# Transformer layer: forgetting and stick-breaking attention, output projection, convolved gated feed-forward

A Trainium2 kernel in Tile, and a series of changes to it. Each change is traced through the code, then its result is given.

The kernel runs one transformer layer on 256 tokens of width 2048: eight forgetting-attention heads, eight stick-breaking heads, an output projection and a convolved gated feed-forward. Most weight tiles are loaded into `w_raw`, split by the scalar and vector engines into `w_hi` and `w_lo`, and multiplied in three products that accumulate in PSUM. Heads are Python generators in `heads`, advanced two at a time by `step()` between weight tiles, so that their instructions are traced among those of the projections. The last 1024 output columns of the first group use seven block products, traced by the generator `in_seven`. Buffers are tiles that share the slots of a tag; reads, writes, slot releases and a few explicit edges order the instructions.

## The inputs

The reference program's inputs, by name, type and shape:

~~~text
x: float32 [1, 256, 2048]
attn_norm: float32 [1, 2048]
w_in: float32 [1, 2048, 6152]
b_forget: float32 [1, 8]
q_norm: float32 [1, 128]
k_norm: float32 [1, 128]
out_norm_fox: float32 [1, 1024]
out_norm_sb: float32 [1, 1024]
w_out: float32 [1, 2048, 2048]
ffn_norm: float32 [1, 2048]
w_up: float32 [1, 2048, 11264]
conv_w: float32 [1, 3, 11264]
conv_b: float32 [1, 11264]
w_down: float32 [1, 5632, 2048]
~~~

## The kernel

This version passes the check below. Parts that the changes do not touch are left out, as marked.

~~~python
from collections import deque
from contextlib import ExitStack, nullcontext
from itertools import chain
import concourse.bass as bass
import concourse.tile as tile
from concourse import mybir
from concourse._compat import with_exitstack
F32 = mybir.dt.float32
F32R = mybir.dt.float32r
AF = mybir.ActivationFunctionType
ALU = mybir.AluOpType
AX = mybir.AxisListType
P = 128
D = 2048
S = 256
NT = S // P
KT = D // P
HD = 128
NH = 8
WF = NH * HD
IN_COLS = 6 * WF + NH
DFF = 5632
NFT = DFF // P
EPS = 1e-6
BIG = -1.0e30
QSCALE = HD ** -0.5
C_ID, C_ONE = (P * i for i in range(2))
C_MF = 2 * P
C_MS = C_MF + P
C_COLS = C_MF + 2 * P
AHEAD = 200
WINDOW = 2
FFN_PARTS = [(f, min(f + 8, NFT)) for f in range(0, NFT, 8)]
ORDER = "uuusususususususususususususus"
LAST_ORDER = "uususususususussss0s1ss3s2"
# ... lines 36 to 55 left out
):
# ... lines 57 to 61 left out
    const = ctx.enter_context(tc.tile_pool(name="const", bufs=1))
    big = ctx.enter_context(tc.tile_pool(name="big", bufs=1))
    small = ctx.enter_context(tc.tile_pool(name="small", bufs=4))
    psa = ctx.enter_context(tc.tile_pool(name="psa", bufs=2, space=bass.MemoryType.PSUM))
    psb = ctx.enter_context(tc.tile_pool(name="psb", bufs=2, space=bass.MemoryType.PSUM))
    def f32(t):
        return t.bitcast(F32)
    NC2 = 2 * NFT
    cs = const.tile([P, C_MF], F32, name="cs")
    prow = const.tile([50, P], F32, name="prow")
    bf = const.tile([P, NH], F32, name="bf")
    x2 = big.tile([P, NT, D], F32, name="x2", tag="x2")
    xt = [x2[:, t, :] for t in range(NT)]
    xp = xf.rearrange("(t p) d -> p t d", p=P)
    def load_x(k, n):
        nc.sync.dma_start(x2[:, :, k * P : (k + n) * P], xp[:, :, k * P : (k + n) * P])
    ident = cs[:, C_ID : C_ID + P]
    ones = cs[:, C_ONE : C_ONE + P]
    def load_parameters(masks):
        r0 = KT
        for src, n in (
            (ffn_norm, KT), (out_norm_fox, NH), (out_norm_sb, NH), (q_norm, 1), (k_norm, 1)
        ):
            nc.sync.dma_start(prow[r0 : r0 + n, :], src[0].rearrange("(n p) -> n p", p=P))
            r0 += n
        nc.sync.dma_start(cs[:, P:], cst[:, P:C_MF])
        nc.sync.dma_start(masks, cst[:, C_MF:])
        nc.sync.dma_start(bf, b_forget.to_broadcast([P, NH]))
    def rsqrt(out_, ss, scale, n):
        a = small.tile([P, n], F32, name="rs_a", tag=f"rs_a{n}")
        y = small.tile([P, n], F32, name="rs_y", tag=f"rs_y{n}")
        u = small.tile([P, n], F32, name="rs_u", tag=f"rs_u{n}")
        dve.tensor_scalar(a, ss, scale, EPS, op0=ALU.mult, op1=ALU.add)
        act.activation(y, a, AF.Ln)
        act.activation(y, y, AF.Exp, scale=-0.5)
        dve.tensor_tensor(u, a, y, op=ALU.mult)
        dve.tensor_tensor(u, u, y, op=ALU.mult)
        dve.tensor_scalar(u, u, -0.5, 1.5, op0=ALU.mult, op1=ALU.add)
        dve.tensor_tensor(out_, y, u, op=ALU.mult)
    pcol = const.tile([P, 50], F32, name="pcol")
    ga = const.tile([P, KT], F32, name="ga")
# ... lines 103 to 105 left out
    def columns(dst, rows, n):
        pp = psb.tile([P, 512], F32, name="pp", tag="t")
        nc.tensor.transpose(pp[:, :n], rows, ident[:n, :n])
        dve.tensor_copy(dst, pp[:, :n])
    hT = [None] * KT
    def new_tokens(g):
        t = big.tile([P, 4, 2, S], F32R, name=f"hT{g}", tag=f"hT{g}")
        hT[4 * g : 4 * g + 4] = [t[:, i] for i in range(4)]
    for g in range(4):
        new_tokens(g)
    def transposed_split(k, g, n=2):
        ps = psb.tile([P, 2, S], F32, name="ps_x", tag="t")
        for j in range(n):
            for t in range(NT):
                nc.tensor.transpose(
                    ps[:, j, t * P : (t + 1) * P], xt[t][:, (k + j) * P : (k + j + 1) * P], ident
                )
        for j in range(n):
            i = k + j
            act.activation(hT[i][:, 0, :], ps[:, j, :], AF.Identity, scale=g[:, i : i + 1])
        for j in range(n):
            i = k + j
            dve.scalar_tensor_tensor(
                hT[i][:, 1, :], ps[:, j, :], g[:, i : i + 1], f32(hT[i][:, 0, :]),
                op0=ALU.mult, op1=ALU.subtract,
            )
    def sums_of_squares(ss, c, tiles=range(NT)):
        for t in tiles:
            junk = late.tile([P, 512], F32, name="junk", tag="raw", bufs=4)
            act.activation(junk, xt[t][:, c * 512 : (c + 1) * 512], AF.Square, accum_out=ss[:, t, c : c + 1])
    def token_factors(ss, n, diagonal=True):
        rstd = const.tile([P, NT], F32, name=f"rstd{n}")
        ssum = small.tile([P, NT], F32, name="ssum", tag="ssum")
        dve.tensor_reduce(ssum, ss, axis=AX.X, op=ALU.add)
        rsqrt(rstd, ssum, 1.0 / D, NT)
        dg = []
        for t in range(NT if diagonal else 0):
            dg.append(small.tile([P, P], F32, name="dg", tag="dg", bufs=2))
            dve.tensor_scalar(dg[t], ident, rstd[:, t : t + 1], None, op0=ALU.mult)
        return rstd, dg
    def in_every_partition(dg, n, pool):
        R = pool.tile([P, S], F32, name=f"R{n}")
        pr = psb.tile([P, S], F32, name="pr", tag="t")
        for t in range(NT):
            nc.tensor.matmul(pr[:, t * P : (t + 1) * P], ones, dg[t], start=t == 0, stop=t == NT - 1)
        dve.tensor_copy(R, pr)
        return R
    waiting, heads = deque(), deque()
    def step():
        for g in list(waiting)[:WINDOW]:
            if next(g, g) is g:
                waiting.remove(g)
        stepped = 0
        while stepped < min(WINDOW, len(heads)):
            g = heads[stepped]
            if next(g, g) is g:
                heads.remove(g)
            else:
                stepped += 1
    def finish():
        while waiting or heads:
            step()
    def load(src):
        raw = wraw.tile([P, 2048], F32, name="w_raw", tag="w_raw")
        a, b = src.shape[1:]
        nc.sync.dma_start(raw[:, : a * b].rearrange("p (a b) -> p a b", a=a), src)
        return raw
    def split(raw, a, b):
        hi = whi.tile([P, 2048], F32R, name="w_hi", tag="w_hi")
        lo = wlo.tile([P, 2048], F32R, name="w_lo", tag="w_lo")
        n = a * b
        act.copy(hi[:, :n], raw[:, :n])
        dve.tensor_tensor(lo[:, :n], raw[:, :n], f32(hi[:, :n]), op=ALU.subtract)
        return (
            hi[:, :n].rearrange("p (a b) -> p a b", a=a),
            lo[:, :n].rearrange("p (a b) -> p a b", a=a),
        )
    def weights(src, a, b):
        with tc.high_priority(offset=AHEAD):
            return split(load(src), a, b)
    def rows_of(w, k0, n, c0, cols):
        return w[k0 * P : (k0 + n) * P, c0 : c0 + cols].rearrange("(k p) c -> p k c", p=P)
    def in_three(accs, parts, n, lhs, starts, stops, more=False):
        hi, lo = parts
        order = [(i, l, hi) for i in range(n) for l in range(2)] + [(i, 0, lo) for i in range(n)]
        for j, (i, l, r) in enumerate(order):
            for t, o in enumerate(accs):
                nc.tensor.matmul(
                    o, lhs(i, l, t), r[:, i, :], start=starts and j == 0,
                    stop=stops and j == 3 * n - 1, skip_group_check=more,
                )
    def of_half(h, part, t):
        return h[:, part, t * P : (t + 1) * P]
    def token_major(lhs, w, k0, nk, c0, cols, behind=iter(())):
        acc = psa.tile([P, NT, 512], F32, name="acc", tag="acc")
        for k in range(0, nk, 4):
            parts = weights(rows_of(w, k0 + k, 4, c0, cols), 4, cols)
            in_three(
                [acc[:, t, :cols] for t in range(NT)], parts, 4,
                lambda i, part, t: of_half(lhs(k + i), part, t), k == 0, k + 4 == nk,
            )
            step()
            next(behind, None)
        return acc
    def from_features(acc, parts, kh, n=8, low_first=False):
        hi, lo = parts
        def high(k, i, j):
            nc.tensor.matmul(
                acc[:, j, :], hi[:, i, j * P : (j + 1) * P],
                hT[k].rearrange("p a b -> p (a b)"), start=k == 0, stop=low_first and k == KT - 1,
            )
        def low(k, i, j):
            nc.tensor.matmul(
                acc[:, j, S:], lo[:, i, j * P : (j + 1) * P], hT[k][:, 0, :],
                start=False, stop=not low_first and k == KT - 1,
            )
        for i0 in range(0, 8, n):
            for product in (low, high) if low_first else (high, low):
                for i in range(i0, i0 + n):
                    for j in range(2):
                        product(8 * kh + i, i, j)
    def feature_major(w, c0, pool, tag):
        acc = pool.tile([P, 2, 512], F32, name="pu", tag=tag)
        for kh in range(2):
            from_features(acc, weights(rows_of(w, 8 * kh, 8, c0, 2 * P), 8, 2 * P), kh, low_first=kh == 1)
            step()
        return acc
    def summed(pool, acc, tag, **kw):
        t2 = pool.tile([P, 2, S], F32, name="t2", tag=tag, **kw)
        with tc.high_priority(offset=2 * AHEAD):
            act.copy(t2, acc[:, :, S:])
            dve.tensor_tensor(t2, acc[:, :, :S], t2, op=ALU.add)
        return t2
    with ExitStack() as actx:
        at = actx.enter_context(tc.tile_pool(name="at", bufs=1))
        pss = actx.enter_context(tc.tile_pool(name="pss", bufs=2, space=bass.MemoryType.PSUM))
        tmp = actx.enter_context(tc.tile_pool(name="tmp", bufs=2))
        wraw = actx.enter_context(tc.tile_pool(name="wraw", bufs=3))
        whi = actx.enter_context(tc.tile_pool(name="whi", bufs=2))
        wlo = actx.enter_context(tc.tile_pool(name="wlo", bufs=2))
        late = actx.enter_context(tc.tile_pool(name="late", bufs=1))
        def project(c0, cols):
            return token_major(lambda k: hT[k], wi, 0, KT, c0, cols)
        def scaled(dst, ps, t):
            act.activation(dst, ps, AF.Identity, scale=rstd1[:, t : t + 1])
        def to_heads(dst, rows, t, scale):
            ps = psb.tile([P, 4, P], F32, name="ps_h", tag="t")
# ... lines 253 to 260 left out
        def fox_rows(acc, dst, g, steps=2):
            rows = []
            for t in range(NT):
                raw = late.tile([P, 512], F32, name="raw", tag="raw", bufs=4)
                scaled(raw, acc[:, t, :], t)
                rows.append(raw)
            for t in range(NT):
                raw = rows[t]
                r3 = raw.rearrange("p (h d) -> p h d", h=4)
                sq = late.tile([P, 512], F32, name="sq", tag="raw", bufs=4)
                dve.tensor_tensor(sq, raw, raw, op=ALU.mult)
                ss = small.tile([P, 4], F32, name="ss", tag="ss")
                dve.tensor_reduce(ss, sq.rearrange("p (h d) -> p h d", h=4), axis=AX.X, op=ALU.add)
                r = small.tile([P, 4], F32, name="r", tag="r")
# ... lines 275 to 281 left out
        oT_fox = late.tile([P, NH, 2, S], F32R, name="oT_fox")
        oT = [oT_fox[:, h] for h in range(NH)]
        vA_rest = late.tile([P, WF], F32, name="vA_rest", tag="two_heads")
        done = []
        ssq = [late.tile([P, S], F32, name=f"ssq{i}") for i in range(2)]
        def attended(po, h, g, group):
            if len(done) == NH:
                two = late.tile([P, 2, 2, S], F32R, name="oT89", tag="two_heads")
                oT.extend([two[:, 0], two[:, 1]])
                oT.extend(late.tile([P, 2, S], F32R, name=f"oT{i}") for i in range(NH + 2, 2 * NH - 4))
# ... lines 292 to 301 left out
            else:
                sq = tmp.tile([P, S], F32, name="osq", tag="t1", bufs=3)
                act.activation(sq, po, AF.Square)
                dve.tensor_tensor(ssq[group], ssq[group], sq, op=ALU.add)
        zeros = at.tile([P, S], mybir.dt.bfloat16, name="zeros")
# ... lines 307 to 312 left out
        idle = pss.tile([P, S], F32, name="idle", tag="s")
        def keep_busy(n):
            for _ in range(n):
                nc.tensor.matmul(idle, zeros[:, :P], zeros, start=True, stop=True)
        ss1 = const.tile([P, NT, 4], F32, name="ss1")
        def opening():
            acc = psa.tile([P, NT, 512], F32, name="acc", tag="acc")
            pairs = [[(0, 1), (1, 1)]] + [[(0, 2)]] * 7
            raws, parts = [], []
            def load_w(c, which=None, queue=nc.sync):
                if c == len(raws):
                    raw = wraw.tile([P, 2048], F32, name="w_raw", tag="w_raw")
                    raws.extend([raw[:, :1024], raw[:, 1024:]])
                for i, n in [(which, 1)] if which is not None else [(0, 2)]:
                    queue.dma_start(
                        raws[c][:, i * 512 : (i + n) * 512].rearrange("p (a b) -> p a b", a=n),
                        rows_of(wi, 2 * c + i, n, 0, 512),
                    )
            def split_w(c):
                hi = whi.tile([P, 2048], F32R, name="w_hi", tag="w_hi")
                lo = wlo.tile([P, 2048], F32R, name="w_lo", tag="w_lo")
# ... lines 334 to 350 left out
            def multiply(c, i, n, high):
                hi, lo = (p[:, i : i + n] for p in parts[c])
                order = [(j, l, hi) for j in range(n) for l in range(2)] if high else [(j, 0, lo) for j in range(n)]
                for m, (j, l, r) in enumerate(order):
                    for t in range(NT):
                        nc.tensor.matmul(
                            acc[:, t, :], of_half(hT[2 * c + i + j], l, t), r[:, j, :],
                            start=high and c == i == m == 0, stop=not high and c == 7 and m == n - 1,
                        )
# ... lines 360 to 379 left out
            def behind(c):
                if c:
                    transposed_split(2 * c + 2, ga)
                split_w(c + 1)
# ... lines 384 to 404 left out
        masks = at.tile([P, 2 * P], F32, name="masks")
# ... lines 406 to 411 left out
        go_on = at.tile([P, 3 * P], F32, name="go_on")
        nc.gpsimd.memset(go_on, 1.0)
        nc.gpsimd.memset(go_on[:, P - 1 : P], 0.0)
        gq = const.tile([P, 1], F32, name="gq")
        dve.tensor_scalar(gq, g_q, QSCALE, None, op0=ALU.mult)
        low = big.tile([P, 2, 16 * P], F32R, name="low", tag="x2")
        scored = []
        def of_four(t):
            return t.rearrange("p (h s) -> p h s", h=4)
        def full_tile(name):
            return at.tile([P, 4, P], F32, name=name, tag="full", bufs=4)
        def high_tile(name):
            return at.tile([P, 4, S], F32R, name=name, tag="high", bufs=2)
        def fox_queries(half):
            hi, lo = (of_four(low[:, half, 4 * P * i : 4 * P * (i + 1)]) for i in range(2))
            return (full_tile(f"qA{half}"), None, None), (None, hi, lo)
        def fox_keys(half):
            hi, lo = high_tile(f"kA{half}"), of_four(low[:, half, 8 * P :])
            return (full_tile(f"kA{half}_0"), hi[:, :, :P], lo[:, :, :P]), (None, hi[:, :, P:], lo[:, :, P:]), (hi, lo)
        def of_parts(o, a, b, start, stop):
            for i, (j, k) in enumerate(((0, 0), (0, 1), (1, 0))):
                nc.tensor.matmul(o, a[j], b[k], start=start and i == 0, stop=stop and i == 2)
        qT0 = fox_queries(0)
        waiting.append(fox_rows(acc_q0, qT0, gq, 4))
        step()
        vA_parts = at.tile([P, 2, WF], F32R, name="vA", tag="vA")
        vA = (vA_parts[:, 0], vA_parts[:, 1], vA_rest)
        def values(dst, acc):
            hi, lo, rest = dst
            scaled(hi, acc[:, 0, :], 0)
            scaled(rest, acc[:, 1, :], 1)
            dve.scalar_tensor_tensor(
                lo, acc[:, 0, :], rstd1[:, 0:1], f32(hi), op0=ALU.mult, op1=ALU.subtract
            )
        lf = at.tile([P, NT, NH], F32, name="lf")
        for j in range(3):
            acc = project(2 * WF + 344 * j, 344)
            n = 344 if j < 2 else 336
            for t in range(NT):
                if j == 2:
                    dve.scalar_tensor_tensor(
                        lf[:, t, :], acc[:, t, 336:344], rstd1[:, t : t + 1], bf,
                        op0=ALU.mult, op1=ALU.add,
                    )
            values([v[:, 344 * j : 344 * j + n] for v in vA], acc[:, :, :n])
        c_of = at.tile([P, NT, NH], F32, name="c_of")
        minus_c = [at.tile([P, 4, S], F32, name=f"minus_c{i}", tag=f"minus_c{i}") for i in range(2)]
        dram = actx.enter_context(tc.tile_pool(name="dram", bufs=1, space=bass.MemoryType.DRAM))
        c_rows = dram.tile([NH, S], F32, name="c_rows")
        def gates():
            la = tmp.tile([P, NT, NH], F32, name="la", tag="la")
            act.activation(la, lf, AF.Abs)
            act.activation(la, la, AF.Exp, scale=-1.0)
            act.activation(la, la, AF.Ln, bias=1.0)
            dve.scalar_tensor_tensor(lf, lf, 0.0, la, op0=ALU.min, op1=ALU.subtract)
            yield
            pr = psb.tile([P, S], F32, name="pcr", tag="t")
            for t in range(NT):
                nc.tensor.transpose(pr[:NH, t * P : (t + 1) * P], lf[:, t, :], ident)
            sums = tmp.tile([P, S], F32, name="sums", tag="t1", bufs=3)
            dve.tensor_tensor_scan(
                sums[:NH], go_on[:NH, P:], pr[:NH], 0.0, op0=ALU.mult, op1=ALU.add
            )
            mine = tmp.tile([P, S], F32, name="mine", tag="t1", bufs=3)
            act.activation(mine[:NH], sums[:NH], AF.Identity, scale=-1.0)
            yield
            pc = psb.tile([P, NT, NH], F32, name="pc", tag="t")
            for t in range(NT):
                nc.tensor.transpose(pc[:, t, :], sums[:NH, t * P : (t + 1) * P], ident[:NH, :NH])
            dve.tensor_copy(c_of, pc)
            nc.gpsimd.dma_start(c_rows, mine[:NH])
            for i in range(2):
                rows = c_rows[4 * i : 4 * i + 4, :]
                nc.gpsimd.dma_start(minus_c[i], rows.unsqueeze(0).to_broadcast([P, 4, S]))
        waiting.append(gates())
        step()
        def weighted(v, hs, w):
            wp, w1 = w
            po = psb.tile([P, S], F32, name="ps_o", tag="t")
            for i, (j, k) in enumerate(((0, 0), (0, 1), (1, 0))):
                nc.tensor.matmul(po, v[j][:, hs], wp[:, k], start=i == 0, stop=False)
            nc.tensor.matmul(po[:, P:], v[2][:, hs], w1, start=False, stop=True)
            return po
        def weights_tiles(name):
            return (
                tmp.tile([P, 2, S], F32R, name=name, tag="pT"),
                tmp.tile([P, P], F32, name=f"{name}1", tag="pT1"),
            )
        def transposed_weights(e, name):
            pt = pss.tile([P, 3, P], F32, name="ps_p", tag="s")
            for i in range(3):
                nc.tensor.transpose(pt[:, i, :], e[:, i, :], ident)
            w, w1 = weights_tiles(name)
            pt0 = pt[:, 0:2, :].rearrange("p a b -> p (a b)")
            act.copy(w[:, 0], pt0)
            act.copy(w1, pt[:, 2, :])
            dve.tensor_tensor(w[:, 1], pt0, f32(w[:, 0]), op=ALU.subtract)
            return w, w1
        def fox_head(h, qT, kT, first):
            while any(g in waiting for g in first):
                yield
            ps = pss.tile([P, 3, P], F32, name="ps_s", tag="s")
            s0, s1 = ps[:, 0, :], ps[:, 1:3, :].rearrange("p a b -> p (a b)")
            j = h % 4
            nc.tensor.matmul(s0, qT[0][0][:, j, :], kT[0][0][:, j, :], start=True, stop=False)
            of_parts(s1, [t[:, j, :] for t in qT[1][1:]], [t[:, j, :] for t in kT[2]], False, True)
            scored.append(h)
            pr = tmp.tile([P, 3, P], F32, name="pr", tag="pr")
            p0, p1 = pr[:, 0, :], pr[:, 1:3, :].rearrange("p a b -> p (a b)")
            for o, s, t in ((p0, s0, 0), (p1, s1, 1)):
                dve.scalar_tensor_tensor(
                    o, minus_c[h // 4][:, h % 4, : (t + 1) * P], c_of[:, t, h : h + 1], s, op0=ALU.add, op1=ALU.add
                )
            diagonal = pr[:, 0::2, :]
            dve.tensor_tensor(diagonal, diagonal, mask2, op=ALU.add)
            nm = small.tile([P, NT], F32, name="nm", tag="nm")
            dve.tensor_reduce(nm[:, 0:1], p0, axis=AX.X, op=ALU.max, negate=True)
            dve.tensor_reduce(nm[:, 1:2], p1, axis=AX.X, op=ALU.max, negate=True)
            l = small.tile([P, NT], F32, name="l", tag="l")
            act.activation(p0, p0, AF.Exp, bias=nm[:, 0:1], accum_out=l[:, 0:1])
            act.activation(p1, p1, AF.Exp, bias=nm[:, 1:2], accum_out=l[:, 1:2])
            rl = small.tile([P, NT], F32, name="rl", tag="rl")
            dve.reciprocal(rl, l)
            dve.tensor_scalar(p0, p0, rl[:, 0:1], None, op0=ALU.mult)
            dve.tensor_scalar(p1, p1, rl[:, 1:2], None, op0=ALU.mult)
            for _ in range(3 if h < 4 else 2):
                yield
            w = transposed_weights(pr, "pT")
            yield
            attended(weighted(vA, slice(h * HD, (h + 1) * HD), w), h, g_fox, 0)
        for half in range(2):
            if half:
                qT = fox_queries(1)
                waiting.append(fox_rows(project(512, 512), qT, gq, 3))
                step()
            else:
                qT = qT0
            kT = fox_keys(half)
            waiting.append(fox_rows(project(WF + 512 * half, 512), kT, g_k))
            step()
            first = list(waiting)
            for h in range(4 * half, 4 * half + 4):
                heads.append(fox_head(h, qT, kT, first))
        B0 = 3 * WF + NH
        R1 = at.tile([P, S], F32, name="R1")
        row1 = dram.tile([NT, P], F32, name="row1")
# ... lines 558 to 575 left out
        def last_rows(name, n):
            return [late.tile([P, 4 * P], F32R, name=name, tag="raw", bufs=4) for _ in range(n)]
        def sb_queries(half):
            places = []
            def parts(i):
                if not places:
                    assert scored[:4] == [0, 1, 2, 3]
                    two = last_rows("q1_parts", 2) if half else [low[:, 0, 4 * P * j : 4 * P * (j + 1)] for j in (2, 3)]
                    places.extend((full_tile(f"qB{half}_0"), *(of_four(t) for t in two)))
                return tuple(o[:, i : i + 2, :] for o in places)
            return sb_heads(B0 + 512 * half, QSCALE, parts)
        def sb_keys(half):
            places = []
            def parts(i):
                if not places:
                    lows = last_rows("k1_low", 2) if half else [low[:, 0, 4 * P * j : 4 * P * (j + 1)] for j in range(2)]
                    places.extend((full_tile(f"kB{half}_0"), high_tile(f"kB{half}"), lows))
                full, hi, lows = places
                return full[:, i : i + 2, :], hi[:, i : i + 2, :], lows[i // 2].rearrange("p (h s) -> p h s", h=2)
            return sb_heads(B0 + WF + 512 * half, 1.0, parts)
        def backwards(t):
            n = t.shape[1]
            end = t[:, n - 1 :]
            return bass.AP(tensor=end.tensor, offset=end.offset, ap=[list(end.ap[0]), [-1, n]])
        def sb_head(h, qT, kT, v):
            (q0, *q), (k0, *k) = qT[h % 4], kT[h % 4]
            ps = pss.tile([P, 3, P], F32, name="ps_z", tag="s")
            zz = ps.rearrange("p a b -> p (a b)")
            nc.tensor.matmul(ps[:, 0, :], q0, k0, start=True, stop=False)
            of_parts(ps[:, 1:3, :].rearrange("p a b -> p (a b)"), q, k, False, True)
            scored.append(NH + h)
            e = tmp.tile([P, 3, P], F32, name="e", tag="pr")
            flat = e.rearrange("p a b -> p (a b)")
            act.activation(flat, zz, AF.Abs)
            act.activation(flat, flat, AF.Exp, scale=-1.0)
            act.activation(flat, flat, AF.Ln, bias=1.0)
            sp, after = (
                tmp.tile([P, 3 * P], F32, name=name, tag=name, bufs=1) for name in ("sp", "after")
            )
            diagonal = sp.rearrange("p (a b) -> p a b", a=3)[:, 0::2, :]
            dve.scalar_tensor_tensor(sp, zz, 0.0, flat, op0=ALU.max, op1=ALU.add)
            dve.tensor_tensor(diagonal, diagonal, limit2, op=ALU.min)
            dve.tensor_tensor_scan(
                backwards(after), backwards(go_on), backwards(sp), 0.0, op0=ALU.mult, op1=ALU.add
            )
            dve.tensor_tensor(flat, zz, after, op=ALU.subtract)
            act.activation(flat, flat, AF.Exp)
            diagonal = e[:, 0::2, :]
            dve.tensor_tensor(diagonal, diagonal, limit2, op=ALU.min)
            yield
            yield
            w, w1 = transposed_weights(e, "w")
            yield
            while not v:
                yield
            attended(weighted(v, slice((h % 4) * HD, (h % 4 + 1) * HD), (w, w1)), h, g_sb, 1)
        in_order = tc.keep_in_program_order
        blocks, sums = [], []
        def block_sums():
            full = at.tile([P, 2, 4, S], F32, name="oT_full", tag="vA")
            blocks.append(full.rearrange("p a b s -> p (a b) s"))
            in_order(dve.tensor_tensor(blocks[0], f32(oT_fox[:, :, 0, :]), f32(oT_fox[:, :, 1, :]), op=ALU.add))
            a11, a21, a12, a22 = (full[:, h, :, t * P : (t + 1) * P] for h in range(2) for t in range(2))
            in_order(dve.tensor_tensor(a11, a11, a21, op=ALU.subtract))
            in_order(dve.tensor_tensor(a21, a21, a22, op=ALU.subtract))
            in_order(dve.scalar_tensor_tensor(a22, a11, -1.0, a22, op0=ALU.mult, op1=ALU.subtract))
            in_order(dve.tensor_tensor(a12, a12, a22, op=ALU.add))
        def block_parts():
            sums.extend(big.tile([P, NH, S], F32R, name="oT_sums", tag=f"hT{g}") for g in (1, 2))
            in_order(act.copy(sums[0], blocks[0]))
            in_order(dve.tensor_tensor(sums[1], blocks[0], f32(sums[0]), op=ALU.subtract))
        for half in range(2):
            qT = sb_queries(half)
            kT = sb_keys(half)
            if half:
                block_sums()
            v = []
            earlier = list(heads)
            for h in range(4 * half, 4 * half + 4):
                heads.append(sb_head(h, qT, kT, v))
            acc = project(B0 + 2 * WF + 512 * half, 512)
            assert not half or not any(g in heads for g in earlier)
            v.extend(
                at.tile([P, 512], dt, name=f"{name}{half}", tag=tag, bufs=1)
# ... lines 660 to 662 left out
        ss2 = const.tile([P, NT, 4], F32, name="ss2")
        def next_rows(c):
            if c < 3:
                new_tokens(c)
            for k in range(4 * c, 4 * c + 4, 2):
                transposed_split(k, g_ffn)
            yield
        def residual(t, c, ps, factor):
            xs = xt[t][:, c : c + 512]
            dve.scalar_tensor_tensor(xs, ps, factor[:, t : t + 1], xs, op0=ALU.mult, op1=ALU.add)
        def in_seven(c0, plus_rg, minus_rg):
            w11, w12, w21, w22 = (rows_of(wo, 4 * h, 4, c0 + 512 * i, 512) for h in range(2) for i in range(2))
            banks = {}
            def of_heads(h, t):
                return lambda i, part, _: of_half(oT[4 * h + i], part, t)
            def of_sums(h, t):
                return lambda i, part, _: sums[part][:, 4 * h + i, t * P : (t + 1) * P]
            def plus(into, src):
                with tc.high_priority(offset=AHEAD):
                    nc.gpsimd.dma_start(
                        into.rearrange("p (a b) -> p a b", a=4), src, accum_op=ALU.add
                    )
            def product(bank, lhs, parts, to, factor=plus_rg):
                new = bank not in banks
                if new:
                    banks[bank] = pss.tile([P, 512], F32, name=bank, tag="s")
                in_three([banks[bank]], parts, 4, lhs, new, True, more=not new)
                residual(to[0], c0 + 512 * to[1], banks[bank], factor)
            with tc.high_priority(offset=AHEAD):
                x11 = load(w11)
                x12 = big.tile([P, 2048], F32, name="x12", tag="hT0")
                nc.sync.dma_start(x12.rearrange("p (a b) -> p a b", a=4), w12)
                parts = split(x11, 4, 512)
            block_parts()
            w = at.tile([P, 2048], F32, name="w_sum", tag="vA")
            in_order(dve.tensor_tensor(w, x11, x12, op=ALU.add))
            product("bank_a", of_heads(0, 0), parts, (0, 0))
            yield
            product("bank_c", of_heads(1, 0), weights(w21, 4, 512), (0, 0))
            yield
            with tc.high_priority(offset=AHEAD):
                parts = split(w, 4, 512)
            plus(w, w22)
            plus(x12, w22)
            product("bank_b", of_sums(0, 1), parts, (1, 1))
            yield
            product("bank_b", of_sums(1, 0), weights(w22, 4, 512), (0, 1))
            yield
            with tc.high_priority(offset=AHEAD):
                parts = split(w, 4, 512)
            plus(w, w21)
            product("bank_a", of_sums(1, 1), parts, (0, 1), minus_rg)
            yield
            with tc.high_priority(offset=AHEAD):
                parts = split(x12, 4, 512)
            product("bank_a", of_sums(0, 0), parts, (1, 1), minus_rg)
            yield
            with tc.high_priority(offset=AHEAD):
                parts = split(w, 4, 512)
            product("bank_a", of_heads(1, 1), parts, (1, 0))
        for group in range(2):
            rg = const.tile([P, NT], F32, name=f"rg{group}")
            if group == 1:
                for _ in range(2):
                    next(seven)
                    step()
                finish()
            for c in range(4 if group else 2):
                acc = token_major(
                    lambda k: oT[group * NH + k], wo, group * NH, NH, 512 * c, 512,
                    seven if group else iter(()),
                )
                if group == c == 0:
                    assert scored[: NH + 4] == list(range(NH + 4))
                    x2 = big.tile([P, NT, D], F32, name="x2", tag="x2")
                    xt[:] = [x2[:, t, :] for t in range(NT)]
                    for t in range(NT):
                        nc.gpsimd.dma_start(xt[t], xf[t * P : (t + 1) * P, :])
                if c == 0:
                    pg = psb.tile([P, NT], F32, name="pg", tag="t")
                    for t in range(NT):
                        nc.tensor.matmul(
                            pg[:, t : t + 1], ssq[group][:, t * P : (t + 1) * P], ones[:, 0:1],
                            start=t == 0, stop=t == NT - 1,
                        )
                    rsqrt(rg, pg, 1.0 / WF, NT)
                    if group == 0:
                        minus_rg = const.tile([P, NT], F32, name="minus_rg")
                        dve.tensor_scalar(minus_rg, rg, -1.0, None, op0=ALU.mult)
                        seven = in_seven(1024, rg, minus_rg)
                for t in range(NT):
                    residual(t, 512 * c, acc[:, t, :], rg)
                if group == 1:
                    sums_of_squares(ss2, c)
                    if c == 1:
                        waiting.append(chain(next_rows(0), next_rows(1)))
                    elif c > 1:
                        waiting.append(next_rows(c))
    rstd2, dg2 = token_factors(ss2, 2)
    ccol = const.tile([P, 4, NC2], F32, name="ccol")
    wlo = ctx.enter_context(tc.tile_pool(name="wlo2", bufs=3))
    whi = ctx.enter_context(tc.tile_pool(name="whi2", bufs=3))
    wraw = ctx.enter_context(tc.tile_pool(name="wraw2", bufs=4))
    wsum = ctx.enter_context(tc.tile_pool(name="wsum", bufs=1))
    ff = ctx.enter_context(tc.tile_pool(name="ff", bufs=2))
    fu = ctx.enter_context(tc.tile_pool(name="fu", bufs=1))
    psf = ctx.enter_context(tc.tile_pool(name="psf", bufs=2, space=bass.MemoryType.PSUM))
    crow = ff.tile([NC2, 4, P], F32, name="crow", tag="val", bufs=1)
    nc.sync.dma_start(crow[:, :3, :], conv_w[0].rearrange("w (n p) -> n w p", p=P))
    nc.sync.dma_start(crow[:, 3, :], conv_b[0].rearrange("(n p) -> n p", p=P))
    up = [fu.tile([P, 2, 2 + S], F32, name=f"up{i}") for i in range(2)]
    for u in up:
        dve.memset(u[:, :, 0:2], 0.0)
    tokens = []
    def parameters():
        pc = psb.tile([P, 4, NC2], F32, name="pcc", tag="t")
        for i in range(4):
            nc.tensor.transpose(pc[:, i, :], crow[:, i, :], ident[:NC2, :NC2])
        dve.tensor_copy(ccol, pc)
    steps = []
    def new_step(load, sums, prepare, matmuls, follow=None):
        steps.append((load, sums, prepare, matmuls, follow))
    class Part:
        def __init__(self, f_lo, f_hi):
            self.f_lo, self.f_hi = f_lo, f_hi
            self.pairs, self.gates, self.sums = [], [], []
    def convolved(ps, f0, tag, bufs):
        u = up[f0 // 2 % 2 ^ (f0 >= NFT)]
        yield
        t2 = ff.tile([P, 2, S], F32, name="t2", tag="t2")
        act.copy(t2, ps[:, :, S:])
        dve.tensor_tensor(t2, ps[:, :, :S], t2, op=ALU.add)
        R = tokens[0].unsqueeze(1).to_broadcast([P, 2, S])
        dve.tensor_tensor(u[:, :, 2:], t2, R, op=ALU.mult)
        yield
        yield
        a = ff.tile([P, 2, S], F32, name=tag, tag=tag, bufs=bufs)
        taps = [ff.tile([P, 2, S], F32, name="tap", tag="t2") for _ in range(2)]
# ... lines 801 to 816 left out
    def gate_follows(part, ps, f0):
        a = yield from convolved(ps, f0, "gate", 4)
        yield
        act.activation(a, a, AF.Silu)
        part.gates.append(a)
    T5, S2, S4, T7 = (0, 1), (1, 1), (1, 0), (0, 0)
    def val_follows(part, ps, f0):
# ... lines 824 to 827 left out
        g2 = ff.tile([P, 2, 2, S], F32R, name="g2", tag="g2", bufs=7)
# ... lines 829 to 844 left out
        if n == half - 1:
            both = [(part.gates[n], part.gates[n + half]) for n in range(half)]
            yield
            for gs in both:
                s = ff.tile([P, 2, 2, 2, S], F32R, name="s", tag="s")
# ... lines 850 to 856 left out
    def up_pieces(part, f0, follows):
        c0 = f0 * P + (DFF if follows is val_follows else 0)
        cell = []
        def piece(kh):
            mem = {}
            def loads():
                mem["raw"] = load(rows_of(wu, 8 * kh, 8, c0, 2 * P))
            def prepare():
                mem["parts"] = split(mem["raw"], 8, 2 * P)
            def matmuls():
                if kh == 0:
                    cell.append(psa.tile([P, 2, 512], F32, name="pu", tag="acc"))
                from_features(cell[0], mem["parts"], kh, 8 if c0 else 4, kh == 1 and part.f_lo == 0)
            new_step(loads, None, prepare, matmuls, (lambda: follows(part, cell[0], f0)) if kh else None)
# ... lines 871 to 873 left out
        yield
    def added(c, ps, t, op=ALU.add, final=False, n=512):
        xs = xt[t][:, c : c + n]
        dve.tensor_tensor(xs, xs, ps, op=op)
        if final:
            nc.sync.dma_start(of[t * P : (t + 1) * P, c : c + n], xs)
        yield
    def down_in_seven(part, c0, last_of_all):
# ... lines 882 to 886 left out
        def of_pairs(h, t):
            return lambda i, p, _: part.pairs[(nk * h + i) // 2][:, p, i % 2, t * P : (t + 1) * P]
        def of_sums(q):
            n, t = q
            return lambda i, p, _: part.sums[i // 2][:, p, n, i % 2, t * P : (t + 1) * P]
        def plus(into, src):
            nc.gpsimd.dma_start(
                mem[into][:, : nk * 512].rearrange("p (a b) -> p a b", a=nk), src, accum_op=ALU.add
            )
        def product(bank, new, lhs, weights, to, op=ALU.add, load_=None, sums=None, then=None):
            t, h = to
            def loads():
                for name, src in load_ or ():
                    mem[name] = load(src)
            def prepare():
                mem["parts", bank, to] = split(mem[weights], nk, 512)
                if then:
                    then()
            def matmuls():
                if new:
                    pool, tag = (psf, "a") if bank == "bank_a" else (psb, "t")
                    mem[bank] = pool.tile([P, 512], F32, name=bank, tag=tag)
                in_three([mem[bank]], mem["parts", bank, to], nk, lhs(), new, True, more=not new)
            new_step(
                loads, sums, prepare, matmuls,
                lambda: added(c0 + 512 * h, mem[bank], t, op),
            )
        def first_sum():
            mem["w"] = wsum.tile([P, 2048], F32, name="w_sum", tag="w_sum")
            w, x, y = (mem[m][:, : nk * 512] for m in ("w", "11", "12"))
            dve.tensor_tensor(w, x, y, op=ALU.add)
# ... lines 918 to 928 left out
        def third_sum():
            product("bank_a", False, lambda: of_sums(T7), "12", (1, 1), ALU.subtract)
        def with_w22():
            product("bank_b", False, lambda: of_sums(S4), "22", (0, 1), load_=[("22", w22)])
# ... lines 933 to 937 left out
    def down_plain(part, c):
# ... lines 939 to 942 left out
        def piece(kh):
            mem = {}
            def loads():
                mem["raw"] = load(rows_of(wd, part.f_lo + 4 * kh, 4, c, 512))
            def prepare():
                mem["parts"] = split(mem["raw"], 4, 512)
            def product(some):
                hi, lo = mem["parts"]
                order = [(i, l, hi) for i in range(4) for l in range(2)] + [(i, 0, lo) for i in range(4)]
                for j, (i, l, r) in enumerate(order):
                    g = part.pairs[2 * kh + i // 2][:, :, i % 2]
                    for (t, c0, cols), o in some:
                        nc.tensor.matmul(
                            o, of_half(g, l, t), r[:, i, c0 : c0 + cols],
                            start=kh == 0 and j == 0, stop=kh == n - 1 and j == 11,
                        )
            def matmuls():
                if kh == 0 and ends:
                    for i, (_, _, cols) in enumerate(sizes):
                        pool, tag = ((psa, "acc"), (psf, "a"), (psb, "t"))[i]
                        cells.append(pool.tile([P, 512], F32, name="bank_a", tag=tag)[:, :cols])
                elif kh == 0:
                    acc = psa.tile([P, NT, 512], F32, name="acc", tag="acc")
# ... lines 966 to 969 left out
            def follow():
                for (t, c0, cols), o in zip(sizes, cells):
                    yield from added(c + c0, o, t, final=True, n=cols)
# ... lines 973 to 998 left out
    LOAD, SUM, SPLIT = 6, 4, 2
    following = []
    def follow():
        following[:] = [g for g in following if next(g, g) is not g]
    for n in range(-LOAD, len(steps) + 8):
        def at(ahead, what):
            if 0 <= n + ahead < len(steps) and steps[n + ahead][what]:
                return steps[n + ahead][what]()
# ... lines 1007 to 1022 left out
def _constants():
    import numpy as np
    c = np.zeros((P, C_COLS), np.float32)
    i, j = np.arange(P)[:, None], np.arange(P)[None, :]
    c[:, C_ID : C_ID + P] = i == j
    c[:, C_ONE : C_ONE + P] = 1.0
    c[:, C_MF : C_MF + P] = np.where(j > i, BIG, 0.0)
    c[:, C_MS : C_MS + P] = np.where(j >= i, 0.0, -BIG)
    return c
_INS = [
# ... lines 1033 to 1035 left out
_OUTS = [((1, S, D), "float32")]
def kernel(**inputs):
# ... lines 1038 to 1046 left out
    for name, a in given.items():
        arrays[f"in_{name}_dram"] = a
        args.append(nc.dram_tensor(f"in_{name}_dram", a.shape, _mybir.dt.from_np(a.dtype), kind="ExternalInput").ap())
    for i, (shape, dtype) in enumerate(_OUTS):
        dt = _mybir.dt.from_np(_np.dtype(dtype))
        args.append(nc.dram_tensor(f"out_{i}_dram", shape, dt, kind="ExternalOutput").ap())
# ... lines 1053 to 1058 left out
~~~

## The check

Each version is built for the chip and then run in the instruction-level simulator with its race detector on. The run must end, and the outputs must be finite and agree with the reference within bounds. A version can fail by a data race (a PSUM bank conflict among them), a semaphore race, a deadlock, NaN or inf, wrong values, a read of memory that it has not written, or a refusal by the build. The simulator fills memory that was never written with NaN and refuses most reads of bytes that still belong to an earlier tile. Tile gives a tile its slot at its first write; tiles of one tag take their slots in the order in which the code first writes them, while other ready work may be reordered; a deadlock over slots is found when the kernel is built.

## Change 1, to the kernel above

~~~diff
--- before.py
+++ after.py
@@ -170,12 +170,19 @@
         a, b = src.shape[1:]
         nc.sync.dma_start(raw[:, : a * b].rearrange("p (a b) -> p a b", a=a), src)
         return raw
+    in_turn, last_split = [], []
     def split(raw, a, b):
         hi = whi.tile([P, 2048], F32R, name="w_hi", tag="w_hi")
         lo = wlo.tile([P, 2048], F32R, name="w_lo", tag="w_lo")
         n = a * b
-        act.copy(hi[:, :n], raw[:, :n])
-        dve.tensor_tensor(lo[:, :n], raw[:, :n], f32(hi[:, :n]), op=ALU.subtract)
+        with ExitStack() as turn:
+            for ins in in_turn:
+                turn.enter_context(tc.issue_after(ins.ins))
+            last = [act.copy(hi[:, :n], raw[:, :n])]
+            last.append(dve.tensor_tensor(lo[:, :n], raw[:, :n], f32(hi[:, :n]), op=ALU.subtract))
+        last_split[:] = last
+        if in_turn:
+            in_turn[:] = last
         return (
             hi[:, :n].rearrange("p (a b) -> p a b", a=a),
             lo[:, :n].rearrange("p (a b) -> p a b", a=a),
@@ -497,6 +504,7 @@
                 tmp.tile([P, 2, S], F32R, name=name, tag="pT"),
                 tmp.tile([P, P], F32, name=f"{name}1", tag="pT1"),
             )
+        last_head = []
         def transposed_weights(e, name):
             pt = pss.tile([P, 3, P], F32, name="ps_p", tag="s")
             for i in range(3):
@@ -504,8 +512,8 @@
             w, w1 = weights_tiles(name)
             pt0 = pt[:, 0:2, :].rearrange("p a b -> p (a b)")
             act.copy(w[:, 0], pt0)
-            act.copy(w1, pt[:, 2, :])
-            dve.tensor_tensor(w[:, 1], pt0, f32(w[:, 0]), op=ALU.subtract)
+            copied = act.copy(w1, pt[:, 2, :])
+            last_head[:] = [copied, dve.tensor_tensor(w[:, 1], pt0, f32(w[:, 0]), op=ALU.subtract)]
             return w, w1
         def fox_head(h, qT, kT, first):
             while any(g in waiting for g in first):
@@ -685,19 +693,25 @@
             def product(bank, lhs, parts, to, factor=plus_rg):
                 new = bank not in banks
                 if new:
-                    banks[bank] = pss.tile([P, 512], F32, name=bank, tag="s")
+                    pool, tag = (psb, "t") if bank == "bank_b" else (pss, "s")
+                    banks[bank] = pool.tile([P, 512], F32, name=bank, tag=tag)
                 in_three([banks[bank]], parts, 4, lhs, new, True, more=not new)
                 residual(to[0], c0 + 512 * to[1], banks[bank], factor)
+            w, x12 = (
+                pool.tile([P, 2048], F32, name=name, tag=tag)
+                for pool, name, tag in ((at, "w_sum", "vA"), (big, "x12", "hT0"))
+            )
             with tc.high_priority(offset=AHEAD):
-                x11 = load(w11)
-                x12 = big.tile([P, 2048], F32, name="x12", tag="hT0")
-                nc.sync.dma_start(x12.rearrange("p (a b) -> p a b", a=4), w12)
-                parts = split(x11, 4, 512)
-            block_parts()
-            w = at.tile([P, 2048], F32, name="w_sum", tag="vA")
-            in_order(dve.tensor_tensor(w, x11, x12, op=ALU.add))
+                for into, src in ((w, w11), (x12, w12)):
+                    nc.sync.dma_start(into.rearrange("p (a b) -> p a b", a=4), src)
+            yield
+            yield
+            yield
+            with tc.issue_after(last_head[0].ins), tc.issue_after(last_head[1].ins):
+                parts = split(w, 4, 512)
+                in_order(dve.tensor_tensor(w, w, x12, op=ALU.add))
+                block_parts()
             product("bank_a", of_heads(0, 0), parts, (0, 0))
-            yield
             product("bank_c", of_heads(1, 0), weights(w21, 4, 512), (0, 0))
             yield
             with tc.high_priority(offset=AHEAD):
@@ -720,17 +734,17 @@
             with tc.high_priority(offset=AHEAD):
                 parts = split(w, 4, 512)
             product("bank_a", of_heads(1, 1), parts, (1, 0))
-        for group in range(2):
-            rg = const.tile([P, NT], F32, name=f"rg{group}")
+        rgs = [const.tile([P, NT], F32, name=f"rg{group}") for group in range(2)]
+        minus_rg = const.tile([P, NT], F32, name="minus_rg")
+        seven = in_seven(1024, rgs[0], minus_rg)
+        in_turn.extend(last_split)
+        for group, rg in enumerate(rgs):
             if group == 1:
-                for _ in range(2):
-                    next(seven)
-                    step()
                 finish()
             for c in range(4 if group else 2):
                 acc = token_major(
                     lambda k: oT[group * NH + k], wo, group * NH, NH, 512 * c, 512,
-                    seven if group else iter(()),
+                    seven,
                 )
                 if group == c == 0:
                     assert scored[: NH + 4] == list(range(NH + 4))
@@ -747,9 +761,7 @@
                         )
                     rsqrt(rg, pg, 1.0 / WF, NT)
                     if group == 0:
-                        minus_rg = const.tile([P, NT], F32, name="minus_rg")
                         dve.tensor_scalar(minus_rg, rg, -1.0, None, op0=ALU.mult)
-                        seven = in_seven(1024, rg, minus_rg)
                 for t in range(NT):
                     residual(t, 512 * c, acc[:, t, :], rg)
                 if group == 1:
@@ -758,6 +770,7 @@
                         waiting.append(chain(next_rows(0), next_rows(1)))
                     elif c > 1:
                         waiting.append(next_rows(c))
+    in_turn.clear()
     rstd2, dg2 = token_factors(ss2, 2)
     ccol = const.tile([P, 4, NC2], F32, name="ccol")
     wlo = ctx.enter_context(tc.tile_pool(name="wlo2", bufs=3))
~~~

The change starts `in_seven` during the first group, loads its first weights straight into `w_sum` and `x12`, moves `bank_b` to `psb`, and chains each `split` behind an earlier one. Two things are to be checked: whether `oT_full` can give up slot `vA` before anything ordered ahead of `block_parts` needs `w_sum`, and whether heads still running get their `pss` slots beside `bank_a` and `bank_c`.

`oT_full` holds the one slot of tag `vA` from `block_sums` on, and its last readers stand in `block_parts`: `act.copy(sums[0], blocks[0])` and the subtraction into `sums[1]`. `w_sum` has the same tag, and its first write is now the load of `w11`. After three yields `in_seven` traces `split(w, 4, 512)`, `in_order(dve.tensor_tensor(w, w, x12, op=ALU.add))` and `block_parts()`. The load waits for the release of `oT_full`, the release for the subtraction in `block_parts`, that subtraction, kept in program order, for the sum before it, and the sum reads `w`, so it waits for the load. The circle is closed. Every later split is issued after `split(w, 4, 512)`, so `w21` and the first two weight tiles of group 1 fill the three `w_raw` slots and the load of `w22` finds none.

In `pss` a head writes and reads each bank inside one resumption. `bank_a` keeps one of two slots and `bank_c` ends with its `residual`, so heads could share the second slot; the circle over `vA` is what stops the build.

Verdict: it deadlocks.

Result: the version deadlocked.

~~~text
DeadlockException: Deadlock detected!
Tile w_sum_2918 (needed by I-2920, InstDMACopy from kernel.py::706) is waiting for a slot of tag 'vA' of pool 'at' (bufs=1); all of that tag's slots are held by oT_full_2644.
Tile w_raw_3196 (needed by I-3197, InstDMACopy from kernel.py::171) is waiting for a slot of tag 'w_raw' (without tag= or offset=, a tile's tag is its name) of pool 'wraw' (bufs=3); all of that tag's slots are held by w_raw_3093, w_raw_3116, w_raw_3166.
If the tiles on a line above must be live at the same time, raise bufs= for their tag or give some of them another tag.
  line 1066, in kernel: with _tile.TileContext(nc) as tc:
~~~

## Change 2, to the kernel above

This one passes the check and is taken as given; a later change starts from it.

~~~diff
--- before.py
+++ after.py
@@ -632,23 +632,29 @@
         in_order = tc.keep_in_program_order
         blocks, sums = [], []
         def block_sums():
-            full = at.tile([P, 2, 4, S], F32, name="oT_full", tag="vA")
-            blocks.append(full.rearrange("p a b s -> p (a b) s"))
-            in_order(dve.tensor_tensor(blocks[0], f32(oT_fox[:, :, 0, :]), f32(oT_fox[:, :, 1, :]), op=ALU.add))
-            a11, a21, a12, a22 = (full[:, h, :, t * P : (t + 1) * P] for h in range(2) for t in range(2))
+            for h, tag in enumerate(("minus_c1", "blocks")):
+                blocks.append(at.tile([P, 4, S], F32, name=f"oT_blocks{h}", tag=tag))
+                some = slice(4 * h, 4 * h + 4)
+                in_order(dve.tensor_tensor(
+                    blocks[h], f32(oT_fox[:, some, 0, :]), f32(oT_fox[:, some, 1, :]), op=ALU.add
+                ))
+            a11, a21, a12, a22 = (blocks[h][:, :, t * P : (t + 1) * P] for h in range(2) for t in range(2))
             in_order(dve.tensor_tensor(a11, a11, a21, op=ALU.subtract))
             in_order(dve.tensor_tensor(a21, a21, a22, op=ALU.subtract))
             in_order(dve.scalar_tensor_tensor(a22, a11, -1.0, a22, op0=ALU.mult, op1=ALU.subtract))
             in_order(dve.tensor_tensor(a12, a12, a22, op=ALU.add))
         def block_parts():
             sums.extend(big.tile([P, NH, S], F32R, name="oT_sums", tag=f"hT{g}") for g in (1, 2))
-            in_order(act.copy(sums[0], blocks[0]))
-            in_order(dve.tensor_tensor(sums[1], blocks[0], f32(sums[0]), op=ALU.subtract))
+            places = [[t[:, 4 * h : 4 * h + 4] for t in sums] for h in range(2)]
+            for (hi, _), block in zip(places, blocks):
+                in_order(act.copy(hi, block))
+            for (hi, lo), block in zip(places, blocks):
+                in_order(dve.tensor_tensor(lo, block, f32(hi), op=ALU.subtract))
         for half in range(2):
             qT = sb_queries(half)
-            kT = sb_keys(half)
             if half:
                 block_sums()
+            kT = sb_keys(half)
             v = []
             earlier = list(heads)
             for h in range(4 * half, 4 * half + 4):
~~~

## Change 3, to the kernel above

~~~diff
--- before.py
+++ after.py
@@ -667,6 +667,17 @@
             for k in range(4 * c, 4 * c + 4, 2):
                 transposed_split(k, g_ffn)
             yield
+        full = at.tile([P, 2, 4, S], F32, name="oT_full", tag="vA")
+        flat = full.rearrange("p a b s -> p (a b) s")
+        dve.tensor_tensor(flat, f32(oT_fox[:, :, 0, :]), f32(oT_fox[:, :, 1, :]), op=ALU.add)
+        (a11, a21), (a12, a22) = ((full[:, h, :, t * P : (t + 1) * P] for t in range(2)) for h in range(2))
+        dve.tensor_tensor(a11, a11, a21, op=ALU.subtract)
+        dve.tensor_tensor(a21, a21, a22, op=ALU.subtract)
+        dve.scalar_tensor_tensor(a22, a11, -1.0, a22, op0=ALU.mult, op1=ALU.subtract)
+        dve.tensor_tensor(a12, a12, a22, op=ALU.add)
+        sums = [big.tile([P, NH, S], F32R, name="oT_sums", tag=f"hT{g}") for g in (1, 2)]
+        act.copy(sums[0], flat)
+        dve.tensor_tensor(sums[1], flat, f32(sums[0]), op=ALU.subtract)
         def residual(t, c, ps, factor):
             xs = xt[t][:, c : c + 512]
             dve.scalar_tensor_tensor(xs, ps, factor[:, t : t + 1], xs, op0=ALU.mult, op1=ALU.add)
~~~

The change adds, after the heads are queued, a second computation of the block sums into a new `oT_full` and a rebound `sums`, leaving `block_sums` and `block_parts` in place. Two things are to be checked: whether the first `oT_full` has no reader left once the new one takes slot `vA`, and whether `block_parts` and `of_sums` find the intended tiles in `sums`.

`block_sums` writes the first `oT_full` into the one slot of tag `vA`. Its readers in `block_parts` are traced only when `in_seven` is advanced, after the added lines. The added `dve.tensor_tensor(flat, ...)` is the first write of the new `oT_full` under that tag, so it waits until `block_parts` has read `blocks[0]`.

The added `sums = [...]` rebinds the name that `block_parts` and `of_sums` close over. `sums.extend` then appends at indices 2 and 3, and `act.copy(sums[0], blocks[0])` writes the tile that `act.copy(sums[0], flat)` wrote earlier. These two writes of one tile keep their order. The later copy waits for the earlier one, that one for the new `oT_full`, that tile for slot `vA`, and the slot for the later copy, which still has to read the first `oT_full`. The circle is closed.

`w_sum` queues behind for `vA`, so `x11` keeps one of three `w_raw` slots. The split of `w` cannot write its `w_hi`, and two loads whose `w_hi` tiles follow it in that tag keep the other two.

Verdict: it deadlocks.

Result: the version deadlocked.

~~~text
DeadlockException: Deadlock detected!
Tile oT_full_2830 (needed by I-2831, InstTensorTensor from kernel.py::672) is waiting for a slot of tag 'vA' of pool 'at' (bufs=1); all of that tag's slots are held by oT_full_2644.
Tile w_raw_3246 (needed by I-3247, InstDMACopy from kernel.py::171) is waiting for a slot of tag 'w_raw' (without tag= or offset=, a tile's tag is its name) of pool 'wraw' (bufs=3); all of that tag's slots are held by w_raw_3078, w_raw_3177, w_raw_3207.
If the tiles on a line above must be live at the same time, raise bufs= for their tag or give some of them another tag.
  line 1064, in kernel: with _tile.TileContext(nc) as tc:
~~~

## Change 4, on top of change 2

This one passes the check and is taken as given; later changes start from it.

~~~diff
--- before.py
+++ after.py
@@ -170,12 +170,19 @@
         a, b = src.shape[1:]
         nc.sync.dma_start(raw[:, : a * b].rearrange("p (a b) -> p a b", a=a), src)
         return raw
+    in_turn, last_split = [], []
     def split(raw, a, b):
         hi = whi.tile([P, 2048], F32R, name="w_hi", tag="w_hi")
         lo = wlo.tile([P, 2048], F32R, name="w_lo", tag="w_lo")
         n = a * b
-        act.copy(hi[:, :n], raw[:, :n])
-        dve.tensor_tensor(lo[:, :n], raw[:, :n], f32(hi[:, :n]), op=ALU.subtract)
+        with ExitStack() as turn:
+            for ins in in_turn:
+                turn.enter_context(tc.issue_after(ins.ins))
+            last = [act.copy(hi[:, :n], raw[:, :n])]
+            last.append(dve.tensor_tensor(lo[:, :n], raw[:, :n], f32(hi[:, :n]), op=ALU.subtract))
+        last_split[:] = last
+        if in_turn:
+            in_turn[:] = last
         return (
             hi[:, :n].rearrange("p (a b) -> p a b", a=a),
             lo[:, :n].rearrange("p (a b) -> p a b", a=a),
@@ -497,6 +504,7 @@
                 tmp.tile([P, 2, S], F32R, name=name, tag="pT"),
                 tmp.tile([P, P], F32, name=f"{name}1", tag="pT1"),
             )
+        last_head = []
         def transposed_weights(e, name):
             pt = pss.tile([P, 3, P], F32, name="ps_p", tag="s")
             for i in range(3):
@@ -504,8 +512,8 @@
             w, w1 = weights_tiles(name)
             pt0 = pt[:, 0:2, :].rearrange("p a b -> p (a b)")
             act.copy(w[:, 0], pt0)
-            act.copy(w1, pt[:, 2, :])
-            dve.tensor_tensor(w[:, 1], pt0, f32(w[:, 0]), op=ALU.subtract)
+            copied = act.copy(w1, pt[:, 2, :])
+            last_head[:] = [copied, dve.tensor_tensor(w[:, 1], pt0, f32(w[:, 0]), op=ALU.subtract)]
             return w, w1
         def fox_head(h, qT, kT, first):
             while any(g in waiting for g in first):
@@ -691,19 +699,25 @@
             def product(bank, lhs, parts, to, factor=plus_rg):
                 new = bank not in banks
                 if new:
-                    banks[bank] = pss.tile([P, 512], F32, name=bank, tag="s")
+                    pool, tag = (psb, "t") if bank == "bank_b" else (pss, "s")
+                    banks[bank] = pool.tile([P, 512], F32, name=bank, tag=tag)
                 in_three([banks[bank]], parts, 4, lhs, new, True, more=not new)
                 residual(to[0], c0 + 512 * to[1], banks[bank], factor)
+            w, x12 = (
+                pool.tile([P, 2048], F32, name=name, tag=tag)
+                for pool, name, tag in ((at, "w_sum", "vA"), (big, "x12", "hT0"))
+            )
             with tc.high_priority(offset=AHEAD):
-                x11 = load(w11)
-                x12 = big.tile([P, 2048], F32, name="x12", tag="hT0")
-                nc.sync.dma_start(x12.rearrange("p (a b) -> p a b", a=4), w12)
-                parts = split(x11, 4, 512)
-            block_parts()
-            w = at.tile([P, 2048], F32, name="w_sum", tag="vA")
-            in_order(dve.tensor_tensor(w, x11, x12, op=ALU.add))
+                for into, src in ((w, w11), (x12, w12)):
+                    nc.sync.dma_start(into.rearrange("p (a b) -> p a b", a=4), src)
+            yield
+            yield
+            yield
+            with tc.issue_after(last_head[0].ins), tc.issue_after(last_head[1].ins):
+                parts = split(w, 4, 512)
+                in_order(dve.tensor_tensor(w, w, x12, op=ALU.add))
+                block_parts()
             product("bank_a", of_heads(0, 0), parts, (0, 0))
-            yield
             product("bank_c", of_heads(1, 0), weights(w21, 4, 512), (0, 0))
             yield
             with tc.high_priority(offset=AHEAD):
@@ -726,17 +740,17 @@
             with tc.high_priority(offset=AHEAD):
                 parts = split(w, 4, 512)
             product("bank_a", of_heads(1, 1), parts, (1, 0))
-        for group in range(2):
-            rg = const.tile([P, NT], F32, name=f"rg{group}")
+        rgs = [const.tile([P, NT], F32, name=f"rg{group}") for group in range(2)]
+        minus_rg = const.tile([P, NT], F32, name="minus_rg")
+        seven = in_seven(1024, rgs[0], minus_rg)
+        in_turn.extend(last_split)
+        for group, rg in enumerate(rgs):
             if group == 1:
-                for _ in range(2):
-                    next(seven)
-                    step()
                 finish()
             for c in range(4 if group else 2):
                 acc = token_major(
                     lambda k: oT[group * NH + k], wo, group * NH, NH, 512 * c, 512,
-                    seven if group else iter(()),
+                    seven,
                 )
                 if group == c == 0:
                     assert scored[: NH + 4] == list(range(NH + 4))
@@ -753,9 +767,7 @@
                         )
                     rsqrt(rg, pg, 1.0 / WF, NT)
                     if group == 0:
-                        minus_rg = const.tile([P, NT], F32, name="minus_rg")
                         dve.tensor_scalar(minus_rg, rg, -1.0, None, op0=ALU.mult)
-                        seven = in_seven(1024, rg, minus_rg)
                 for t in range(NT):
                     residual(t, 512 * c, acc[:, t, :], rg)
                 if group == 1:
@@ -764,6 +776,7 @@
                         waiting.append(chain(next_rows(0), next_rows(1)))
                     elif c > 1:
                         waiting.append(next_rows(c))
+    in_turn.clear()
     rstd2, dg2 = token_factors(ss2, 2)
     ccol = const.tile([P, 4, NC2], F32, name="ccol")
     wlo = ctx.enter_context(tc.tile_pool(name="wlo2", bufs=3))
~~~

## Change 5, on top of change 4

~~~diff
--- before.py
+++ after.py
@@ -699,25 +699,19 @@
             def product(bank, lhs, parts, to, factor=plus_rg):
                 new = bank not in banks
                 if new:
-                    pool, tag = (psb, "t") if bank == "bank_b" else (pss, "s")
-                    banks[bank] = pool.tile([P, 512], F32, name=bank, tag=tag)
+                    banks[bank] = pss.tile([P, 512], F32, name=bank, tag="s")
                 in_three([banks[bank]], parts, 4, lhs, new, True, more=not new)
                 residual(to[0], c0 + 512 * to[1], banks[bank], factor)
-            w, x12 = (
-                pool.tile([P, 2048], F32, name=name, tag=tag)
-                for pool, name, tag in ((at, "w_sum", "vA"), (big, "x12", "hT0"))
-            )
             with tc.high_priority(offset=AHEAD):
-                for into, src in ((w, w11), (x12, w12)):
-                    nc.sync.dma_start(into.rearrange("p (a b) -> p a b", a=4), src)
-            yield
-            yield
-            yield
-            with tc.issue_after(last_head[0].ins), tc.issue_after(last_head[1].ins):
-                parts = split(w, 4, 512)
-                in_order(dve.tensor_tensor(w, w, x12, op=ALU.add))
-                block_parts()
+                x11 = load(w11)
+                x12 = big.tile([P, 2048], F32, name="x12", tag="hT0")
+                nc.sync.dma_start(x12.rearrange("p (a b) -> p a b", a=4), w12)
+                parts = split(x11, 4, 512)
+            block_parts()
+            w = at.tile([P, 2048], F32, name="w_sum", tag="vA")
+            in_order(dve.tensor_tensor(w, x11, x12, op=ALU.add))
             product("bank_a", of_heads(0, 0), parts, (0, 0))
+            yield
             product("bank_c", of_heads(1, 0), weights(w21, 4, 512), (0, 0))
             yield
             with tc.high_priority(offset=AHEAD):
~~~

The change restores the earlier opening of `in_seven`, with `x11` loaded through `load`, no leading yields and all banks in `pss`, while `seven` still advances from the first group. Two things are to be checked: whether the three banks and the unfinished heads can share the `pss` slots, and whether `rgs[0]` and the reloaded `x2` are written before the first `residual` reads them.

`bank_a` holds one of the two `pss` slots from the first advance to the seventh, and `bank_b` the other from the third to the fourth. The heads resumed between those two, stick-breaking heads 6 and 7, take only a `ps_o` tile in `psb` there, no slot of `pss`. This makes no circle.

`xt` names the first `x2` tile until `token_major` has returned for `c` = 0 of group 0. The first advance, at `k` = 0, already reaches `product("bank_a", ...)`, whose `residual` reads and writes `xt[0]`. So the first `x2` keeps the one slot of tag `x2` at least until that `residual` has run. It waits for `bank_a`, which follows the fox heads' `ps_s` tiles in tag `s`; their matmuls read `low`, and `low` waits for slot `x2`. The circle is closed. With `low` unplaced the fox rows that write it stop, and `x12` waits for `hT0` behind stalled projections.

The same `residual` reads `rgs[0]` before `rsqrt` writes it. That is a second fault, but the build meets the deadlock before anything runs.

Verdict: it deadlocks.

Result: the version deadlocked.

~~~text
DeadlockException: Deadlock detected!
Tile x12_2922 (needed by I-2923, InstDMACopy from kernel.py::708) is waiting for a slot of tag 'hT0' of pool 'big' (bufs=1); all of that tag's slots are held by hT0_76.
Tile low_412 (needed by I-584, InstActivation from kernel.py::265) is waiting for a slot of tag 'x2' of pool 'big' (bufs=1); all of that tag's slots are held by x2_73.
Tile w_hi_1239 (needed by I-1241, InstTensorCopy from kernel.py::181) is waiting for a slot of tag 'w_hi' (without tag= or offset=, a tile's tag is its name) of pool 'whi' (bufs=2); all of that tag's slots are held by w_hi_1102, w_hi_1170.
Tile ps_h_1093 (needed by I-1094, InstMatmult from kernel.py::261) is waiting for a slot of tag 't' of pool 'psb' (bufs=2); all of that tag's slots are held by ps_h_1085, ps_h_579.
[cut]
~~~

## Change 6, on top of change 4

~~~diff
--- before.py
+++ after.py
@@ -175,14 +175,8 @@
         hi = whi.tile([P, 2048], F32R, name="w_hi", tag="w_hi")
         lo = wlo.tile([P, 2048], F32R, name="w_lo", tag="w_lo")
         n = a * b
-        with ExitStack() as turn:
-            for ins in in_turn:
-                turn.enter_context(tc.issue_after(ins.ins))
-            last = [act.copy(hi[:, :n], raw[:, :n])]
-            last.append(dve.tensor_tensor(lo[:, :n], raw[:, :n], f32(hi[:, :n]), op=ALU.subtract))
-        last_split[:] = last
-        if in_turn:
-            in_turn[:] = last
+        act.copy(hi[:, :n], raw[:, :n])
+        dve.tensor_tensor(lo[:, :n], raw[:, :n], f32(hi[:, :n]), op=ALU.subtract)
         return (
             hi[:, :n].rearrange("p (a b) -> p a b", a=a),
             lo[:, :n].rearrange("p (a b) -> p a b", a=a),
~~~

The change removes from `split` the `tc.issue_after` ordering and the recording of its last instructions, leaving the other uses of `in_turn` and `last_split` in place. Two things are to be checked: whether those remaining uses work when both lists stay empty, and whether the `w_hi` and `w_lo` slots can always be freed under the order that priorities, `last_head` and `in_order` leave.

`in_turn, last_split = [], []` still stands above `split`. With nothing recorded, `in_turn.extend(last_split)` adds an empty list and `in_turn.clear()` empties an empty one; no index is taken. `last_head` is filled by `transposed_weights`, apart from both. The removed edges existed only between those two calls, and the reads and writes of `raw`, `hi` and `lo` still order each split.

`w_hi` and `w_lo` have two slots each, taken in code order whatever the priority. In the group loop each split is followed by the `in_three` that reads it, before another split is traced. So when a third tile needs a slot, all readers of the tile two before it are earlier code. Their targets are free by earlier code too: `bank_a` keeps one `pss` slot, `bank_b` one `psb` slot over two advances. The last reads of `x12` and `sums`, at `c` = 1 of group 1, precede `next_rows(0)` at `c` = 2. `last_head` and `in_order` also name earlier instructions, so the earliest unfinished instruction can always run and free its slot.

Verdict: it passes the check.

Result: the version passed the check.
